# GEGLU kernel re-blocked into 2048-row blocks with in-place GELU, products packed into the front input buffer, and reworked load/store semaphores

A Trainium2 kernel in Tile, reviewed for correctness before it was run.

## The reference

~~~python
import numpy as np
from scipy.special import erf
def setup_inputs():
    batch, seq, dim = (32, 512, 2048)
    return {'x': np.random.randn(batch, seq, dim).astype(np.float32)}
def reference(x: np.ndarray) -> np.ndarray:
    half_dim = x.shape[-1] // 2
    x1, x2 = (x[..., :half_dim].copy(), x[..., half_dim:].copy())
    gelu_x1 = 0.5 * x1 * (1 + erf(x1 / np.sqrt(2)))
    return (gelu_x1 * x2).astype(np.float32)
import numpy as _np_drawn
_drawn = setup_inputs
def setup_inputs():
    _np_drawn.random.seed(182683824)
    return _drawn()
~~~

## The kernel before

This version passed the check below.

~~~python
from contextlib import ExitStack
import concourse.bass as bass
import concourse.tile as tile
from concourse import bass_utils, mybir
from concourse._compat import with_exitstack
GELU = mybir.ActivationFunctionType.Gelu
@with_exitstack
def kernel_body(
    ctx: ExitStack,
    tc: tile.TileContext,
    x: bass.AP,
    out: bass.AP,
):
    nc = tc.nc
    P = nc.NUM_PARTITIONS
    x_flat = x.flatten_outer_dims()
    out_flat = out.flatten_outer_dims()
    n_rows, dim = x_flat.shape
    half = dim // 2
    R = 8
    x_t = x_flat.rearrange("(n p r) d -> n p r d", p=P, r=R)
    o_t = out_flat.rearrange("(n p r) d -> n p r d", p=P, r=R)
    n_tiles = x_t.shape[0]
    x_bufs = [nc.alloc_sbuf_tensor(f"x{k}_tile", [P, R, dim], x.dtype) for k in range(2)]
    o_bufs = [nc.alloc_sbuf_tensor(f"o{k}_tile", [P, R, half], out.dtype) for k in range(2)]
    first = [nc.alloc_semaphore(f"first{j}") for j in range(2)]
    ready = [nc.alloc_semaphore(f"ready{k}") for k in range(2)]
    gelu_done = nc.alloc_semaphore("gelu_done")
    mul_done = nc.alloc_semaphore("mul_done")
    tail_stored = nc.alloc_semaphore("tail_stored")
    opened = nc.alloc_semaphore("opened")
    scrap = nc.alloc_sbuf_tensor("scrap_tile", [8, 128], x.dtype)
    n = {sem.name: 0 for sem in [*first, *ready, gelu_done, mul_done, tail_stored, opened]}
    def counted(ins, sem, by):
        ins.then_inc(sem, by)
        n[sem.name] += by
    def load(i, rows, sem):
        ins = nc.sync.dma_start(out=x_bufs[i % 2][:, rows, :], in_=x_t[i][:, rows, :])
        counted(ins, sem, 16)
        return ins
    def store(queue, i, rows, sem):
        queue.wait_ge(mul_done, n[mul_done.name])
        counted(
            queue.dma_start(out=o_t[i][:, rows, :], in_=o_bufs[i % 2][:, rows, :]), sem, 16
        )
    opening = nc.scalar.dma_start(out=scrap[:, :], in_=x_t[0][:8, 0, :128])
    counted(opening, opened, 16)
    for ins in (
        opening,
        load(0, slice(0, 4), first[0]),
        load(0, slice(4, 8), first[1]),
        load(1, slice(0, 8), ready[1]),
    ):
        tc.no_tile_sem_insts.add(ins.ins.name)
    tc.close()
    tc.compile()
    for i in range(n_tiles):
        k = i % 2
        last = i == n_tiles - 1
        pieces = i == 0 or last
        steps = ((0, 2), (2, 4), (4, 8)) if pieces else ((0, 5), (5, 8))
        for lo, hi in steps:
            rows = slice(lo, hi)
            if i == 0 and lo % 4 == 0:
                nc.scalar.wait_ge(first[lo // 4], 16)
            elif lo == 0:
                nc.scalar.wait_ge(ready[k], n[ready[k].name])
            counted(
                nc.scalar.activation(
                    out=o_bufs[k][:, rows, :], in_=x_bufs[k][:, rows, :half], func=GELU
                ),
                gelu_done,
                1,
            )
            nc.vector.wait_ge(gelu_done, n[gelu_done.name])
            counted(
                nc.vector.tensor_mul(
                    out=o_bufs[k][:, rows, :],
                    in0=o_bufs[k][:, rows, :],
                    in1=x_bufs[k][:, rows, half:],
                ),
                mul_done,
                1,
            )
            if pieces and hi % 4 == 0:
                if last:
                    store(nc.sync, i, slice(hi - 4, hi), tail_stored)
                else:
                    store(nc.scalar, i, slice(hi - 4, hi), ready[k])
        if not pieces:
            if i == n_tiles - 2:
                store(nc.sync, i, slice(0, R), tail_stored)
            else:
                store(nc.scalar, i, slice(0, R), ready[k])
        if i + 2 < n_tiles:
            nc.sync.wait_ge(mul_done, n[mul_done.name])
            load(i + 2, slice(0, R), ready[k])
    nc.scalar.wait_ge(opened, 16)
    nc.scalar.drain()
    for sem in (*first, *ready, opened):
        nc.scalar.sem_clear(sem)
    nc.vector.drain()
    nc.vector.sem_clear(gelu_done)
    nc.sync.sem_clear(mul_done)
    nc.sync.wait_ge(tail_stored, n[tail_stored.name]).then_inc(
        tail_stored, -n[tail_stored.name]
    )
_INS = ['x']
_OUTS = [((32, 512, 1024), 'float32')]
def kernel(**inputs):
    import numpy as _np
    import concourse.bacc as _bacc
    import concourse.tile as _tile
    from concourse import mybir as _mybir
    from concourse.bass_utils import run_bass_kernel_spmd as _run
    nc = _bacc.Bacc("TRN2", target_bir_lowering=False, num_devices=1)
    arrays, args = {}, []
    for name in _INS:
        a = _np.ascontiguousarray(inputs[name])
        if a.dtype.kind in "iu":
            a = a.astype(_np.int64)
        arrays[f"in_{name}_dram"] = a
        args.append(nc.dram_tensor(f"in_{name}_dram", a.shape, _mybir.dt.from_np(a.dtype), kind="ExternalInput").ap())
    for i, (shape, dtype) in enumerate(_OUTS):
        dt = _mybir.dt.from_np(_np.dtype(dtype))
        args.append(nc.dram_tensor(f"out_{i}_dram", shape, dt, kind="ExternalOutput").ap())
    with _tile.TileContext(nc) as tc:
        kernel_body(tc, *args)
    r = _run(nc, [arrays], core_ids=[0])
    got = tuple(r.results[0][f"out_{i}_dram"] for i in range(len(_OUTS)))
    return got[0]
~~~

## The change

The kernel drops the separate output buffers. Each of eight blocks now has a front half and a back half of eight rows per partition. GELU runs in place, and the products of both halves are packed densely into the front buffer, so one store per block writes 64 KiB contiguous per partition. Two front buffers alternate and a single back buffer is refilled once its products are done. One counter per front buffer tracks both its loads and its stores, and the last block is stored in pieces to shorten the tail.

~~~diff
--- before.py
+++ after.py
@@ -17,88 +17,91 @@
     out_flat = out.flatten_outer_dims()
     n_rows, dim = x_flat.shape
     half = dim // 2
     R = 8
-    x_t = x_flat.rearrange("(n p r) d -> n p r d", p=P, r=R)
-    o_t = out_flat.rearrange("(n p r) d -> n p r d", p=P, r=R)
-    n_tiles = x_t.shape[0]
-    x_bufs = [nc.alloc_sbuf_tensor(f"x{k}_tile", [P, R, dim], x.dtype) for k in range(2)]
-    o_bufs = [nc.alloc_sbuf_tensor(f"o{k}_tile", [P, R, half], out.dtype) for k in range(2)]
-    first = [nc.alloc_semaphore(f"first{j}") for j in range(2)]
-    ready = [nc.alloc_semaphore(f"ready{k}") for k in range(2)]
+    G = 32
+    J = P // G
+    x_t = x_flat.rearrange("(n j g h r) d -> n h g j r d", j=J, g=G, h=2, r=R)
+    o_t = out_flat.rearrange("(n j g r) d -> n g j r d", j=J, g=G, r=2 * R)
+    n_blocks = o_t.shape[0]
+    front = [nc.alloc_sbuf_tensor(f"a{k}_tile", [P, R * dim], x.dtype) for k in range(2)]
+    back = nc.alloc_sbuf_tensor("b_tile", [P, R * dim], x.dtype)
+    scrap = nc.alloc_sbuf_tensor("scrap_tile", [8, 128], x.dtype)
+    front_moved = [nc.alloc_semaphore(f"front_moved{k}") for k in range(2)]
+    back_loaded = nc.alloc_semaphore("back_loaded")
     gelu_done = nc.alloc_semaphore("gelu_done")
     mul_done = nc.alloc_semaphore("mul_done")
     tail_stored = nc.alloc_semaphore("tail_stored")
     opened = nc.alloc_semaphore("opened")
-    scrap = nc.alloc_sbuf_tensor("scrap_tile", [8, 128], x.dtype)
-    n = {sem.name: 0 for sem in [*first, *ready, gelu_done, mul_done, tail_stored, opened]}
+    n = {
+        sem.name: 0
+        for sem in [*front_moved, back_loaded, gelu_done, mul_done, tail_stored, opened]
+    }
     def counted(ins, sem, by):
         ins.then_inc(sem, by)
         n[sem.name] += by
-    def load(i, rows, sem):
-        ins = nc.sync.dma_start(out=x_bufs[i % 2][:, rows, :], in_=x_t[i][:, rows, :])
-        counted(ins, sem, 16)
         return ins
-    def store(queue, i, rows, sem):
+    def load(b, h):
+        buf, sem = (front[b % 2], front_moved[b % 2]) if h == 0 else (back, back_loaded)
+        return counted(nc.sync.dma_start(out=buf[:, :], in_=x_t[b, h]), sem, 16)
+    def store(queue, b, lo, hi, sem):
         queue.wait_ge(mul_done, n[mul_done.name])
         counted(
-            queue.dma_start(out=o_t[i][:, rows, :], in_=o_bufs[i % 2][:, rows, :]), sem, 16
+            queue.dma_start(
+                out=o_t[b, :, :, lo:hi, :], in_=front[b % 2][:, lo * half : hi * half]
+            ),
+            sem,
+            16,
         )
-    opening = nc.scalar.dma_start(out=scrap[:, :], in_=x_t[0][:8, 0, :128])
+    def compute(b, h, lo, hi):
+        buf = front[b % 2] if h == 0 else back
+        rows = buf[:, :].rearrange("p (r d) -> p r d", d=dim)[:, lo:hi, :]
+        gelu = rows[:, :, :half]
+        counted(nc.scalar.activation(out=gelu, in_=gelu, func=GELU), gelu_done, 1)
+        nc.vector.wait_ge(gelu_done, n[gelu_done.name])
+        packed = front[b % 2][:, (h * R + lo) * half : (h * R + hi) * half]
+        counted(
+            nc.vector.tensor_mul(
+                out=packed.rearrange("p (r d) -> p r d", d=half),
+                in0=gelu,
+                in1=rows[:, :, half:],
+            ),
+            mul_done,
+            1,
+        )
+    opening = nc.scalar.dma_start(out=scrap[:, :], in_=x_t[0, 0, :8, 0, 0, :128])
     counted(opening, opened, 16)
-    for ins in (
-        opening,
-        load(0, slice(0, 4), first[0]),
-        load(0, slice(4, 8), first[1]),
-        load(1, slice(0, 8), ready[1]),
-    ):
+    for ins in (opening, load(0, 0), load(0, 1), load(1, 0)):
         tc.no_tile_sem_insts.add(ins.ins.name)
     tc.close()
     tc.compile()
-    for i in range(n_tiles):
-        k = i % 2
-        last = i == n_tiles - 1
-        pieces = i == 0 or last
-        steps = ((0, 2), (2, 4), (4, 8)) if pieces else ((0, 5), (5, 8))
-        for lo, hi in steps:
-            rows = slice(lo, hi)
-            if i == 0 and lo % 4 == 0:
-                nc.scalar.wait_ge(first[lo // 4], 16)
-            elif lo == 0:
-                nc.scalar.wait_ge(ready[k], n[ready[k].name])
-            counted(
-                nc.scalar.activation(
-                    out=o_bufs[k][:, rows, :], in_=x_bufs[k][:, rows, :half], func=GELU
-                ),
-                gelu_done,
-                1,
-            )
-            nc.vector.wait_ge(gelu_done, n[gelu_done.name])
-            counted(
-                nc.vector.tensor_mul(
-                    out=o_bufs[k][:, rows, :],
-                    in0=o_bufs[k][:, rows, :],
-                    in1=x_bufs[k][:, rows, half:],
-                ),
-                mul_done,
-                1,
-            )
-            if pieces and hi % 4 == 0:
-                if last:
-                    store(nc.sync, i, slice(hi - 4, hi), tail_stored)
-                else:
-                    store(nc.scalar, i, slice(hi - 4, hi), ready[k])
-        if not pieces:
-            if i == n_tiles - 2:
-                store(nc.sync, i, slice(0, R), tail_stored)
-            else:
-                store(nc.scalar, i, slice(0, R), ready[k])
-        if i + 2 < n_tiles:
+    for b in range(n_blocks):
+        k = b % 2
+        last = b == n_blocks - 1
+        loaded = 16 + 32 * (b // 2)
+        nc.scalar.wait_ge(front_moved[k], loaded)
+        for lo, hi in ((0, 5), (5, 8)):
+            compute(b, 0, lo, hi)
+        if last:
+            store(nc.sync, b, 0, R, tail_stored)
+        nc.scalar.wait_ge(back_loaded, 16 * (b + 1))
+        if last:
+            for lo, hi in ((0, 2), (2, 4), (4, 8)):
+                compute(b, 1, lo, hi)
+                if hi % 4 == 0:
+                    store(nc.sync, b, R + hi - 4, R + hi, tail_stored)
+        else:
+            for lo, hi in ((0, 5), (5, 8)):
+                compute(b, 1, lo, hi)
             nc.sync.wait_ge(mul_done, n[mul_done.name])
-            load(i + 2, slice(0, R), ready[k])
+            load(b + 1, 1)
+            store(nc.scalar, b, 0, 2 * R, front_moved[k])
+            if b + 2 < n_blocks:
+                nc.sync.wait_ge(front_moved[k], n[front_moved[k].name])
+                load(b + 2, 0)
     nc.scalar.wait_ge(opened, 16)
     nc.scalar.drain()
-    for sem in (*first, *ready, opened):
+    for sem in (*front_moved, back_loaded, opened):
         nc.scalar.sem_clear(sem)
     nc.vector.drain()
     nc.vector.sem_clear(gelu_done)
     nc.sync.sem_clear(mul_done)
~~~

## The check

The check is the build for the chip, then a run in the instruction-level simulator with its race detector on. The run must end, and the outputs must be finite and agree with the reference within bounds. The ways it can end:

A. it passes
B. a data race: two accesses to the same memory (SBUF, PSUM or DRAM) that nothing orders, a PSUM bank conflict among them
C. a semaphore race: a wait that different increments can meet, or an increment or clear that is not ordered with a wait and can change what the wait sees
D. deadlock or hang: instructions wait on each other for ever, whether the build finds the cycle, the simulator stops, or the run times out
E. NaN or inf turns up in an output or on the way
F. wrong values: finite, but they differ from the reference by more than the check allows
G. a read of memory that was never written or still holds another tile's data, or an access out of bounds
H. the build refuses the kernel: no space, an operand or instruction that the hardware rules do not allow, or a check of the builder such as low-precision accumulation
I. the chip stops the program with an error

## The review, before the run

**Layout.** 16384 rows over 4·32·2·8 = 2048 gives `n_blocks` = 8. Partition p = 4g + j takes row `n*2048 + j*512 + g*16 + h*8 + r`. `o_t` uses the same order with r = 16, and the product of (h, r) lands at `(h*R + r)*half`. The values match the reference.

**Space.** Two fronts and one back of 64 KiB each, plus 512 B of scrap, make about 192.5 KiB per partition. That fits in the roughly 208 KiB usable.

**DMA shapes.** `buf[:, :]` is [128, 16384] against a [32, 4, 8, 2048] source. Element counts and order agree, but the builder might insist on equal shapes. This is a small risk.

**Packing inside one multiply.** Row r writes `r*1024 + c` and reads `r*2048 + c` and `r*2048 + 1024 + c`. Each written address belongs to input row r//2, which an ascending pass has already read. An fp32 `tensor_tensor` has no 2-port mode, per the VectorE skill page, so the pass is ascending.

**Packing across multiplies.**
- The (5,8) front multiply writes 5120..8191, which the (0,5) multiply read as rows 2 and 3.
- The back multiplies write 8192..16383, over front rows 4 to 7.
- Both are write-after-read on the in-order Vector queue, with no semaphore between them. No Vector multiply reads what an earlier one of the same block wrote. A strict detector could object, but the order looks sound.

**Scalar against Vector.** Each multiply waits `gelu_done` at the running count. GELU on rows 5..7 touches 10240 and up, while the first multiply stays below 10240. The back GELU is in another buffer.

**back.** `load(b + 1, 1)` follows Sync's wait on `mul_done` for all of block b. Scalar waits `16 * (b + 1)`, and one load is in flight at a time. Safe.

**front_moved during the loop.** The load brings a buffer's count to 16, the store to 32, the next load to 48. Scalar's `16 + 32 * (b // 2)` gives 16, 48, 80, 112. Sync waits for the store's count before `load(b + 2, 0)`, so loads and stores of a buffer never overlap. Neither queue waits in a cycle.

**Tail stores.** They read 0..8191, 8192..12287 and 12288..16383, each after the matching `mul_done` count. `tail_stored` reaches 48 and is waited in full.

**End of kernel, the place that deserves the least trust.** Follow block 6, the last but one.
- It is not `last`, so it runs `store(nc.scalar, b, 0, 2 * R, front_moved[k])` on `front_moved[0]`. Four loads and four stores take that semaphore to 128, this last store from 112 to 128.
- The only wait that could see 128 is `nc.sync.wait_ge(front_moved[k], n[front_moved[k].name])`. It sits under `if b + 2 < n_blocks`, and 8 < 8 is false.
- Block 7 uses `front_moved[1]`, whose final 112 is waited. The highest value of `front_moved[0]` that anything waits for is therefore 112.
- Scalar then waits only `opened`, drains and runs `nc.scalar.sem_clear(sem)` over `*front_moved`.

A drain waits for the engine to go idle. It does not wait for the DMA's 16 completion increments. The store moves 8 MiB beside an 8 MiB load, so those increments can arrive after the clear and leave the semaphore nonzero. Nothing orders them with the clear, and nothing confirms that block 6's output landed.

The old code avoided this: its `i == n_tiles - 2` branch stored through `tail_stored`, which Sync waits in full. That branch is gone.

**Other clears.** `back_loaded` is waited to 128, `opened` to 16, `gelu_done` to 33 and `mul_done` to 33. Scalar's last `mul_done` wait (28) precedes the GELUs that lead to 33. Safe.

**Numerics and initialisation.** The function and dtype are unchanged, and every byte read was loaded first.

Chances: A 11%, B 14%, C 60%, D 2%, E 1%, F 3%, G 1%, H 7%, I 1%.

Forecast: C

## The result

The version failed with a data race.

~~~text
RaceCondition: Single-core race (core 0)
WRITE(a0_tile) without proper synchronization with prior op READ(a0_tile) which is DVE instruction #1, but this WRITE is only synchronized with DVE instructions through #0.
Prior Instruction I-90 : DVE TensorTensor wait:S[gelu_done]>=1 out=[dt.float32@a0_tile_set:[[16384, 128], [1, 5120]]] in=[dt.float32@a0_tile_set:[[16384, 128], [2048, 5], [1, 1024]], dt.float32@a0_tile_set+1024:[[16384, 128], [2048, 5], [1, 1024]]] op=AluOpType.mult  update:S[mul_done]++1
Current Instruction I-93 : DVE TensorTensor wait:S[gelu_done]>=2 out=[dt.float32@a0_tile_set+5120:[[16384, 128], [1, 3072]]] in=[dt.float32@a0_tile_set+10240:[[16384, 128], [2048, 3], [1, 1024]], dt.float32@a0_tile_set+11264:[[16384, 128], [2048, 3], [1, 1024]]] op=AluOpType.mult  update:S[mul_done]++1
~~~

## The repair

A later version passed the same check. Against the failing version:

~~~diff
--- before.py
+++ after.py
@@ -57,6 +57,8 @@
         rows = buf[:, :].rearrange("p (r d) -> p r d", d=dim)[:, lo:hi, :]
         gelu = rows[:, :, :half]
         counted(nc.scalar.activation(out=gelu, in_=gelu, func=GELU), gelu_done, 1)
+        if n[mul_done.name]:
+            nc.vector.wait_ge(mul_done, n[mul_done.name])
         nc.vector.wait_ge(gelu_done, n[gelu_done.name])
         packed = front[b % 2][:, (h * R + lo) * half : (h * R + hi) * half]
         counted(
@@ -94,7 +96,7 @@
                 compute(b, 1, lo, hi)
             nc.sync.wait_ge(mul_done, n[mul_done.name])
             load(b + 1, 1)
-            store(nc.scalar, b, 0, 2 * R, front_moved[k])
+            store(nc.scalar, b, 0, 2 * R, front_moved[k] if b + 2 < n_blocks else tail_stored)
             if b + 2 < n_blocks:
                 nc.sync.wait_ge(front_moved[k], n[front_moved[k].name])
                 load(b + 2, 0)
~~~

## Which parts matter

Each of these was run through the same check:

- only the part of the repair at lines 60 to 60 (from `nc.vector.wait_ge(gelu_done, n[gelu_done.name])`) of the failing version: failed with a semaphore race ("SemaphoreRace: Activation (I-282) clears semaphore 100:front_moved0 from 128 to 0 but is not ordered after these increments of it, which may then land after it: /   Activation (I-251) (incremented it to 128)")
- only the part of the repair at lines 97 to 97 (from `store(nc.scalar, b, 0, 2 * R, front_moved[k])`) of the failing version: failed with a data race, as before

## Why

**The fault.** The change drops the separate output buffers and writes products back into the buffer the inputs came from: `packed = front[b % 2][:, (h * R + lo) * half : (h * R + hi) * half]`. Input rows are 2048 apart and products are 1024 apart. A multiply therefore writes over input rows that an earlier multiply read. The only Vector wait in `compute` is `nc.vector.wait_ge(gelu_done, n[gelu_done.name])`. It orders Vector after Scalar, and says nothing about an earlier Vector multiply of the same block.

**The message, counted out.** The first `compute` call is block 0, `h` = 0, `(0, 5)`. It raises `n` for `gelu_done` to 1, so its multiply is I-90, which waits `S[gelu_done]>=1`.
- I-90 reads five rows of 2048, elements 0..10239 of `a0_tile`, and writes 0..5119.

The second call is `(5, 8)`, whose multiply I-93 waits `S[gelu_done]>=2`.
- I-93 reads from 10240 up and writes 5120..8191, inside what I-90 read.

I-90 increments `mul_done`, but I-93 does not wait on it. Two GELUs being done does not show that I-90 has finished reading. The tool says so: the write "is only synchronized with DVE instructions through #0", while the earlier reader is #1. The detector does not take queue order on one engine as an ordering for this pair.

The same hazard recurs in every block. The back multiplies write 8192..16383, over front rows 4 to 7, which the two front multiplies read. In the version before, each multiply wrote over the GELU values it read itself in `o_bufs`, and the multiplies of one tile used disjoint rows, so within a tile no multiply overwrote another's input.

**The repair.** The added `nc.vector.wait_ge(mul_done, n[mul_done.name])` makes each multiply wait until all earlier ones have completed. `mul_done` is incremented by the multiply itself, so the wait is a real ordering of the later write after the earlier read, and not a silencing. `if n[mul_done.name]:` only skips the wait when the count is still 0.

With this part alone the data race is gone and the run fails with a semaphore race instead. The line is thus needed for the reported fault, but not enough for the check.

**The second fault.** The other part has nothing to do with the reported race: alone, it fails "with a data race, as before". It mends the end of the kernel. In block 6 the store raises `front_moved[0]` from 112 to 128. The Sync wait that would see 128 sits under `if b + 2 < n_blocks`, and 8 < 8 is false. Scalar then clears the semaphore. The run with only the Vector wait reports exactly this: front_moved0 cleared "from 128 to 0", not ordered after the increment to 128.

Counting that store on `tail_stored` leaves `front_moved[0]` at 112, which Scalar waits for before block 6. The closing `tail_stored` wait then covers the store, with a total of 64. This too is a real ordering.

**Not settled.** The wait stands before all multiplies but the first. It may be more than needed for the first multiply of later blocks, whose front buffer is fresh (block 1) or comes back through a store and a load that are already waited. A narrower placement was not run. The overlap of reads and writes inside one multiply passed in the repaired version.

## On a chip

The VectorE skill page measures a same-engine read-after-write as unsafe without a semaphore and says the drain between ops is no data-visibility fence, but it gives no measurement for a later write over bytes an earlier op reads. Whether this race would corrupt values on a chip is therefore not shown, and an in-order Vector queue makes harm unlikely by inference only.

## The review in hindsight

The review found the very overlap and let it go. It wrote that the (5,8) front multiply writes 5120..8191, "which the (0,5) multiply read as rows 2 and 3", and closed with "A strict detector could object, but the order looks sound." What was assumed there is that the in-order Vector queue counts as an ordering for a write after a read.

The code gave a way to test this. In the version that had passed, no multiply overwrote another's input without semaphore waits between them, so it was no evidence that the detector accepts queue order. The raw section after `tc.close()` contains only the waits written by hand, and Vector waits on nothing but `gelu_done`. With the check's race detector on, an overlap with no semaphore between the two deserved the main forecast, and B was given 14%.

The chosen cause, the uncounted last store on `front_moved[0]` at 128 against a highest wait of 112, was a real second fault. The run with only the Vector wait confirms the count of 128 and the unordered clear. It was not the first failure: the data race appears at the second multiply of block 0, the clear only at the end of the kernel.

## What to carry to other kernels

When a change packs results into the buffer its inputs came from, list for each instruction the bytes it writes against the bytes earlier instructions on the same engine read. This check reported such an overlap, with no semaphore between the two, as a data race, although both sat on the in-order Vector queue. When several faults are found, rank them by where they arise in the run, since here the one in the first block was reported before the one at the closing clears. For each semaphore cleared at the end, compare its final count with the highest value anything waits for, and see that this wait is ordered before the clear.
